# Hybrid decoder forward pass: state-space mixer, forget-gate attention and feed-forward blocks

A Trainium2 kernel in Tile, and a series of changes to it. Each change is traced through the code, then its result is given.

The kernel runs 256 tokens through a state-space mixer, a feed-forward block, attention with forget gates and a second feed-forward block. `stream` walks all weight blocks in order: the sync queue loads a unit into `wraw`, ScalarE and VectorE split it into a high and a low part, and TensorE forms three products per tile in PSUM. What follows a block is a Python generator in one of three first-in-first-out queues, `urgent`, `mid` and `lazy`. `Flow.pump` advances the heads of these queues by a modelled clock, and `Flow.finish` advances them without looking at it; the clock fixes only the order in which instructions are emitted. Rotating buffers `slot` (15), `tok` (4), `mis` (4), `wraw` (3) and the split tiles (4 each) carry the data, and a tile waits for a slot until an earlier tile's last access is over.

## The inputs

The reference program's inputs, by name, type and shape:

~~~text
x: float32 [1, 256, 2048]
a_norm_w: float32 [1, 2048]
a_in_proj: float32 [1, 2048, 10304]
a_conv_w: float32 [1, 4, 6144]
a_conv_b: float32 [1, 6144]
a_dt_bias: float32 [1, 64]
a_A_log: float32 [1, 64]
a_D: float32 [1, 64]
a_gnorm_w: float32 [1, 4096]
a_out_proj: float32 [1, 4096, 2048]
kv_norm_w: float32 [2048]
w_kvf: float32 [2048, 4112]
b_f: float32 [16]
k_norm_w: float32 [128]
b_norm_w: float32 [1, 2048]
w_q: float32 [1, 2048, 2048]
q_norm_w: float32 [1, 128]
w_o: float32 [1, 2048, 2048]
ffn_norm_w: float32 [2, 2048]
w_gate_up: float32 [2, 2048, 11264]
w_down: float32 [2, 5632, 2048]
~~~

## The kernel

This version passes the check below.

~~~python
from collections import deque
from contextlib import ExitStack
import concourse.bass as bass
import concourse.tile as tile
from concourse import mybir
from concourse.masks import make_identity, make_upper_triangular
from concourse._compat import with_exitstack
F32 = mybir.dt.float32
F32R = mybir.dt.float32r
AF = mybir.ActivationFunctionType
ALU = mybir.AluOpType
AX = mybir.AxisListType
PSUM = bass.MemoryType.PSUM
DRAM = bass.MemoryType.DRAM
P = 128
T = 256
NT = T // P
DM = 2048
KD = DM // P
NB = 512
DI = 4096
G = 8
NH = 64
HPG = NH // G
HD = 64
DFF = 5632
NFB = DFF // NB
AH = 16
EPS = 1e-6
SCALE = 128.0 ** -0.5
BIG = 1e30
KT = 4
WARM = 9
RAW = 3
SPL = 4
LAT = 0.3
STEP = 1.3
AHEAD = (4.0, 4.0, 4.0)
C_AN, C_F0, C_KV, C_BN, C_F1 = 0, 16, 32, 48, 64
C_GN = 80
C_QW, C_KW = 112, 113
C_CW = 114
NCOLS = C_CW + 48 * 5
R_DTB, R_AL, R_D, R_BF = 0, 64, 128, 192
NROWS = 208
class Do(tuple):
    def __add__(self, other):
        return Do(tuple(self) + tuple(other))
def E(us):
    return Do((("E", us, None),))
def V(us):
    return Do((("V", us, None),))
def A(us, table=None):
    return Do((("A", us, table),))
def Q(us):
    return Do((("Q", us, None),))
EXP, SILU = "exp", "silu"
SYNC = object()
EVAC = object()
class Task:
    def __init__(self, gen, queue, ready=0.0):
        self.gen, self.queue, self.ready = gen, queue, ready
        self.done, self.evac, self.sync, self.on, self.last = False, False, False, None, "E"
class Flow:
    def __init__(self):
        self.urgent, self.mid, self.lazy = deque(), deque(), deque()
        self.at = {"E": 0.0, "A": 0.0, "V": 0.0, "Q": 0.0}
        self.table, self.current = None, None
    def spawn(self, gen, queue=None):
        q = self.urgent if queue is None else queue
        t = Task(gen, q, max(self.at["E"], self.current.ready if self.current else 0.0))
        q.append(t)
        return t
    def work(self, eng, us, ready=0.0, table=None):
        if table is not None and table != self.table:
            self.table = table
            us += 1.3
        self.at[eng] = max(self.at[eng], ready) + us
        return self.at[eng]
    def advance(self, t):
        outer, self.current = self.current, t
        t.sync = False
        try:
            v = next(t.gen)
            if isinstance(v, Task):
                t.on = v
            elif v is SYNC:
                t.sync = True
            elif v is EVAC:
                t.evac = True
            else:
                for eng, us, table in v:
                    t.ready = self.work(eng, us, t.ready + (0.0 if eng == t.last else LAT), table)
                    t.last = eng
        except StopIteration:
            t.done = t.evac = True
        self.current = outer
    def waits(self, t):
        if t.on is not None and t.on.done:
            t.ready = max(t.ready, t.on.ready)
            t.on = None
        return t.on is not None
    def pump(self):
        for q, ahead in ((self.urgent, AHEAD[0]), (self.mid, AHEAD[1]), (self.lazy, AHEAD[2])):
            while q:
                t = q[0]
                now = self.at["E"]
                if t.done:
                    q.popleft()
                elif self.waits(t) or t.ready > now + (-LAT if t.sync else ahead):
                    break
                elif max(self.at["A"], self.at["V"]) > now + ahead:
                    return
                else:
                    self.advance(t)
    def finish(self, t, evac=False):
        while not (t.evac if evac else t.done):
            first = t.queue[0]
            if first.done:
                t.queue.popleft()
            elif self.waits(first):
                self.finish(first.on)
            else:
                self.advance(first)
class Slot:
    def __init__(self):
        self.tile, self.task = None, None
class Unit:
    def __init__(self, blk, kg, src, width, pieces):
        self.blk, self.kg, self.src, self.width, self.pieces = blk, kg, src, width, pieces
        self.raw = None
class Block:
    def __init__(self, xs, done, fills=None, wcol=None):
        self.xs, self.done, self.fills, self.wcol = xs, done, fills, wcol
        self.units, self.ps, self.task = [], None, None
@with_exitstack
def kernel_body(ctx: ExitStack, tc: tile.TileContext, xT_d, x_d, cols_d, rows_d, wdt_d, win_d,
                     wout_d, gu0_d, dn0_d, wq_d, wk_d, wf_d, wv_d, wo_d, gu1_d, dn1_d, out_d):
    nc = tc.nc
    ctx.enter_context(tc.manual_schedule())
    const = ctx.enter_context(tc.tile_pool(name="const", bufs=1))
    slots = ctx.enter_context(tc.tile_pool(name="slots", bufs=15))
    wraw = ctx.enter_context(tc.tile_pool(name="wraw", bufs=RAW))
    wspl = ctx.enter_context(tc.tile_pool(name="wspl", bufs=SPL))
    work = ctx.enter_context(tc.tile_pool(name="work", bufs=4))
    phase = ctx.enter_context(tc.tile_pool(name="phase", bufs=1))
    small = ctx.enter_context(tc.tile_pool(name="small", bufs=4))
    acc = ctx.enter_context(tc.tile_pool(name="acc", bufs=4, space=PSUM))
    mis = ctx.enter_context(tc.tile_pool(name="mis", bufs=4, space=PSUM))
    dram = ctx.enter_context(tc.tile_pool(name="dram", bufs=1, space=DRAM))
    uid = [0]
    def nm(s):
        uid[0] += 1
        return f"{s}_{uid[0]}"
    def slot(shape, dtype=F32, name="sl"):
        return slots.tile(shape, dtype, tag="slot", name=nm(name))
    def bank(shape):
        return mis.tile(shape, F32, tag="mis", name=nm("mis"))
    def tok(name):
        return work.tile([P, NB], F32, tag="tok", name=nm(name))
    def tiny(width, name):
        return small.tile([P, width], F32, tag=f"{name}{width}", name=nm(name))
    flow = Flow()
    spawn = flow.spawn
    def split_hi(hi, src, scal=None):
        if scal is None:
            nc.scalar.copy(out=hi, in_=src)
        else:
            nc.scalar.activation(hi, src, AF.Copy, scale=scal)
    def split_lo(hi, lo, src, scal=None):
        if scal is None:
            nc.vector.tensor_tensor(out=lo, in0=src, in1=hi.bitcast(F32), op=ALU.subtract)
        else:
            nc.vector.scalar_tensor_tensor(out=lo, in0=src, scalar=scal, in1=hi.bitcast(F32),
                                           op0=ALU.mult, op1=ALU.subtract)
    def split(hi, lo, src, scal=None):
        split_hi(hi, src, scal)
        split_lo(hi, lo, src, scal)
    cols = const.tile([P, NCOLS], F32, name="cols")
    rows = const.tile([P, NROWS], F32, name="rows")
    nc.sync.dma_start(out=cols, in_=cols_d)
    table = const.tile([P, 8], F32, name="table")
    nc.vector.memset(table, 0.0)
    nc.scalar.copy(out=table, in_=table)
    ident = const.tile([P, P], F32, name="ident")
    make_identity(nc, ident)
    triu = const.tile([P, P], F32, name="triu")
    make_upper_triangular(nc, triu)
    ones = const.tile([P, P], F32, name="ones")
    nc.gpsimd.memset(ones, 1.0)
    mhalf = const.tile([P, 4], F32, name="mhalf")
    nc.gpsimd.memset(mhalf, -0.5)
    amask = const.tile([P, 2, P], F32, name="amask")
    nc.gpsimd.memset(amask, 0.0)
    nc.gpsimd.affine_select(out=amask[:, 1, :], in_=amask[:, 1, :], compare_op=ALU.is_ge, fill=-BIG,
                            base=0, pattern=[[-1, P]], channel_multiplier=1)
    h = const.tile([P, NT, DM], F32, name="h")
    def col(i):
        return cols[:, i:i + 1]
    blocks = []
    def wide(xs, src, done, fills=None, wcol=None):
        b = Block(xs, done, fills, wcol)
        for kg in range(len(xs)):
            b.units.append(Unit(b, kg, src[kg].rearrange("p (k n) -> p k n", n=NB), NB, [[0, 1], [2, 3]]))
        blocks.append(b)
    def narrow(xs, src, width, done, wcol=None):
        b = Block(xs, done, None, wcol)
        b.units.append(Unit(b, 0, src, width, [list(range(KT * len(xs)))]))
        blocks.append(b)
    def slot_of(s):
        flow.finish(s.task)
        return s.tile
    def load(u, apart=False, before=None):
        n = sum(len(p) for p in u.pieces)
        u.raw = wraw.tile([P, n, u.width], F32, tag="wraw", name=nm("wraw"))
        for ks in u.pieces if apart else [range(n)]:
            if before is not None:
                before(ks)
            nc.sync.dma_start(out=u.raw[:, ks[0]:ks[-1] + 1, :], in_=u.src[:, ks[0]:ks[-1] + 1, :])
    def split_piece(u, ks):
        n = len(ks)
        us = n * u.width / 1024
        ready = flow.work("V", 1.14 * us, flow.work("A", 0.95 * us, flow.at["E"]) + LAT)
        hi = wspl.tile([P, n, u.width], F32R, tag="whi", name=nm("whi"))
        lo = wspl.tile([P, n, u.width], F32R, tag="wlo", name=nm("wlo"))
        raw = u.raw[:, ks[0]:ks[0] + n, :]
        wcol = u.blk.wcol
        if wcol is None:
            split(hi, lo, raw)
        elif u.width == NB:
            for i, k in enumerate(ks):
                split(hi[:, i, :], lo[:, i, :], raw[:, i, :], col(wcol + u.kg * KT + k))
        else:
            nc.vector.tensor_tensor(out=raw, in0=raw, in1=cols[:, wcol:wcol + n].unsqueeze(2).to_broadcast([P, n, u.width]),
                                    op=ALU.mult)
            split(hi, lo, raw)
        return hi, lo, ready
    def stream(pre_load, pre_split):
        pieces = [(u, ks) for b in blocks for u in b.units for ks in u.pieces]
        units = [u for b in blocks for u in b.units]
        parts = {}
        loaded = [0]
        def load_to(n):
            while loaded[0] < min(n, len(units)):
                i = loaded[0]
                if i in pre_load:
                    pre_load[i]()
                load(units[i], i < 2, load_x0 if i == 0 else None)
                loaded[0] += 1
        def split_to(n):
            for i in range(len(parts), min(n, len(pieces))):
                u, ks = pieces[i]
                if i in pre_split:
                    pre_split[i]()
                parts[i] = split_piece(u, ks)
                if ks is u.pieces[-1]:
                    load_to(units.index(u) + 1 + RAW)
        load_to(RAW)
        split_to(SPL - 1)
        held = deque()
        for i, (u, ks) in enumerate(pieces):
            b = u.blk
            nk = KT * len(b.xs)
            split_to(i + SPL)
            hi, lo, ready = parts[i]
            flow.work("E", 0.0, ready)
            if u.width < NB:
                psT = bank([u.width, T])
                for k in ks:
                    s = slot_of(b.xs[k // KT])
                    xh, xl = s[:, 0, k % KT, :], s[:, 1, k % KT, :]
                    nc.tensor.matmul(psT, lhsT=hi[:, k, :], rhs=xh, start=k == 0, stop=False)
                    nc.tensor.matmul(psT, lhsT=lo[:, k, :], rhs=xh, start=False, stop=False)
                    nc.tensor.matmul(psT, lhsT=hi[:, k, :], rhs=xl, start=False, stop=k == nk - 1)
                flow.work("E", 0.33 * len(ks))
                b.task = spawn(b.done(psT))
                continue
            if b.ps is None:
                held.append(b)
                if len(held) > 2:
                    flow.finish(held.popleft().task, evac=True)
                b.ps = [acc.tile([P, u.width], F32, tag="acc", name=nm("acc")) for _ in range(NT)]
            last = u is b.units[-1] and ks is u.pieces[-1]
            order = [(j, t) for j in range(len(ks)) for t in range(NT)]
            if last:
                order = [(j, t) for t in range(NT) for j in range(len(ks))]
            for n, (j, t) in enumerate(order):
                k = u.kg * KT + ks[j]
                s = slot_of(b.xs[k // KT])
                xh = s[:, 0, k % KT, t * P:(t + 1) * P]
                xl = s[:, 1, k % KT, t * P:(t + 1) * P]
                nc.tensor.matmul(b.ps[t], lhsT=xh, rhs=hi[:, j, :], start=k == 0, stop=False)
                nc.tensor.matmul(b.ps[t], lhsT=xh, rhs=lo[:, j, :], start=False, stop=False)
                nc.tensor.matmul(b.ps[t], lhsT=xl, rhs=hi[:, j, :], start=False, stop=k == nk - 1)
                if n % 2 == 1:
                    flow.work("E", STEP)
                    flow.pump()
            if last:
                b.task = spawn(b.done(b.ps))
                if b.fills is not None:
                    b.fills.task = b.task
        for q in (flow.urgent, flow.mid, flow.lazy):
            while q:
                flow.finish(q[-1])
                q.popleft()
    def rsqrt_of(ss, n, width):
        ms = tiny(width, "ms")
        nc.vector.tensor_scalar(out=ms, in0=ss, scalar1=1.0 / n, scalar2=EPS, op0=ALU.mult, op1=ALU.add)
        r = tiny(width, "rs")
        nc.gpsimd.tensor_tensor(out=r, in0=ms, in1=mhalf[:, :width], op=ALU.pow)
        return r
    def sumsq(src, out1):
        nc.scalar.activation(tok("junk"), src, AF.Square, accum_out=out1)
    def to_slot(dst, src, wcol):
        s = dst.tile = slot([P, 2, KT, T], F32R, "xT")
        for half in range(2):
            ps = bank([P, 2, T])
            for f in range(2):
                for t in range(NT):
                    nc.tensor.transpose(ps[:, f, t * P:(t + 1) * P], src(t, 2 * half + f), ident)
            yield E(0.43)
            if wcol is None:
                split(s[:, 0, 2 * half:2 * half + 2, :], s[:, 1, 2 * half:2 * half + 2, :], ps)
                yield A(0.48) + V(0.6)
            else:
                for f in range(2):
                    k = 2 * half + f
                    split_hi(s[:, 0, k, :], ps[:, f, :], col(wcol + k))
                for f in range(2):
                    k = 2 * half + f
                    split_lo(s[:, 0, k, :], s[:, 1, k, :], ps[:, f, :], col(wcol + k))
                yield A(0.72) + V(0.8)
    def h_slot(dst, j, wcol):
        yield from to_slot(dst, lambda t, f: h[:, t, (4 * j + f) * P:(4 * j + f + 1) * P],
                           None if wcol is None else wcol + 4 * j)
    def softplus(v, n):
        tmp = tok("sp")
        av, u, z, z2 = (tmp[:, i * P:i * P + n] for i in range(4))
        nc.vector.scalar_tensor_tensor(out=av, in0=v, scalar=-1.0, in1=v, op0=ALU.mult, op1=ALU.max)
        nc.scalar.activation(u, av, AF.Exp, scale=-1.0)
        yield V(0.15) + A(0.15, EXP)
        nc.vector.tensor_scalar(out=av, in0=u, scalar1=2.0, scalar2=None, op0=ALU.add)
        nc.vector.reciprocal(out=av, in_=av)
        nc.vector.tensor_tensor(out=z, in0=u, in1=av, op=ALU.mult)
        nc.vector.tensor_tensor(out=z2, in0=z, in1=z, op=ALU.mult)
        yield V(1.0)
        q = av
        m = 8
        nc.vector.tensor_scalar(out=q, in0=z2, scalar1=1.0 / (2 * m + 1), scalar2=None, op0=ALU.mult)
        for k in range(m - 1, 0, -1):
            nc.vector.scalar_tensor_tensor(out=q, in0=q, scalar=1.0 / (2 * k + 1), in1=z2, op0=ALU.add, op1=ALU.mult)
            if k % 3 == 0:
                yield V(0.6)
        nc.vector.scalar_tensor_tensor(out=q, in0=q, scalar=1.0, in1=z, op0=ALU.add, op1=ALU.mult)
        nc.vector.tensor_scalar(out=v, in0=v, scalar1=0.0, scalar2=None, op0=ALU.max)
        nc.vector.scalar_tensor_tensor(out=v, in0=q, scalar=2.0, in1=v, op0=ALU.mult, op1=ALU.add)
        yield V(0.6)
    def out_stage(xs, w_d, wcol):
        ss = const.tile([P, NT, 4], F32, name=nm("ss"))
        nxt = [Slot() for _ in range(4)]
        r = [None]
        def done(j):
            def run(ps):
                for t in range(NT):
                    hb = h[:, t, j * NB:(j + 1) * NB]
                    nc.vector.tensor_tensor(out=hb, in0=hb, in1=ps[t], op=ALU.add)
                    yield V(0.6)
                yield EVAC
                yield SYNC
                yield from h_slot(nxt[j], j, wcol)
                for t in range(NT):
                    sumsq(h[:, t, j * NB:(j + 1) * NB], ss[:, t, j:j + 1])
                    yield A(0.6)
                if j == 3:
                    tot = tiny(NT, "tot")
                    nc.vector.tensor_reduce(out=tot, in_=ss, axis=AX.X, op=ALU.add)
                    r[0] = rsqrt_of(tot, DM, NT)
            return run
        for j in range(4):
            wide(xs, w_d[j], done(j), nxt[j])
        return nxt, r
    def ffn_up(xs, r, gu_d):
        acts = [Slot() for _ in range(NFB)]
        sg = {}
        def gate(nb):
            def run(ps):
                sg[nb] = []
                for t in range(NT):
                    s = tok("sg")
                    nc.scalar.activation(s, ps[t], AF.Silu, scale=r[0][:, t:t + 1])
                    sg[nb].append(s)
                    yield A(0.6, SILU)
            return run
        def up(nb):
            def run(ps):
                s = sg[nb]
                for t in range(NT):
                    nc.vector.scalar_tensor_tensor(out=s[t], in0=ps[t], scalar=r[0][:, t:t + 1], in1=s[t],
                                                   op0=ALU.mult, op1=ALU.mult)
                    yield V(0.66)
                yield EVAC
                yield SYNC
                yield from to_slot(acts[nb], lambda t, f: s[t][:, f * P:(f + 1) * P], None)
            return run
        for nb in range(NFB):
            wide(xs, gu_d[2 * nb], gate(nb))
            wide(xs, gu_d[2 * nb + 1], up(nb), acts[nb])
        return acts
    ssm = phase.tile([P, 8, NH], F32, tag="c2", name="ssm")
    dt, a_t, acum = ssm[:, 0:2, :], ssm[:, 2:4, :], ssm[:, 4:6, :]
    aneg, ea = ssm[:, 6, :], ssm[:, 7, :]
    acT_d = dram.tile([NH, T], F32, name="acT_d")
    rstd = const.tile([P, NT], F32, name="rstd")
    xs1 = [Slot() for _ in range(4)]
    xraw = [None] * 4
    def load_x(kg):
        if kg % 2 == 0:
            xraw[kg] = slot([P, 2, KT, T], F32, "xraw")
            xraw[kg + 1] = xraw[kg]
        if kg > 0:
            nc.sync.dma_start(out=xraw[kg][:, kg % 2], in_=xT_d[:, kg * KT:(kg + 1) * KT, :])
    def load_x0(ks):
        nc.sync.dma_start(out=xraw[0][:, 0, ks[0]:ks[-1] + 1], in_=xT_d[:, ks[0]:ks[-1] + 1, :])
    def split_x(kg):
        def run():
            s = xs1[kg].tile = slot([P, 2, KT, T], F32R, "xT")
            for k in range(KT):
                split(s[:, 0, k, :], s[:, 1, k, :], xraw[kg][:, kg % 2, k, :], col(C_AN + kg * KT + k))
                yield A(0.4) + V(0.4)
        xs1[kg].task = spawn(run())
        return xs1[kg].task
    def stats():
        sq = [slot([P, 2, KT, T], F32, "sq") for _ in range(2)]
        for kg in range(4):
            nc.scalar.activation(sq[kg // 2][:, kg % 2], xraw[kg][:, kg % 2], AF.Square)
            yield A(0.95)
        red = tok("red").rearrange("p (a t) -> p a t", t=T)
        for a in range(2):
            nc.vector.tensor_reduce(out=red[:, a], in_=sq[a].rearrange("p g k t -> p t (g k)"), axis=AX.X, op=ALU.add)
            yield V(2.2)
        yield SYNC
        ps = bank([P, NT, 2])
        for t in range(NT):
            for a in range(2):
                nc.tensor.matmul(ps[:, t, :], lhsT=red[:, a, t * P:(t + 1) * P], rhs=ones[:, 0:2],
                                 start=a == 0, stop=a == 1)
        ms = tiny(NT, "ms")
        nc.vector.tensor_scalar(out=ms, in0=ps[:, :, 0], scalar1=1.0 / DM, scalar2=EPS, op0=ALU.mult, op1=ALU.add)
        nc.gpsimd.tensor_tensor(out=rstd, in0=ms, in1=mhalf[:, :NT], op=ALU.pow)
        yield E(0.5) + V(0.1) + Q(0.96)
    def late_loads():
        nc.sync.dma_start(out=rows, in_=rows_d.partition_broadcast(P))
    x_v = x_d.rearrange("(t p) d -> p t d", p=P)
    def dt_done(psT):
        ps = yield from turn(psT, NH)
        for t in range(NT):
            nc.vector.scalar_tensor_tensor(out=dt[:, t], in0=ps[:, t], scalar=rstd[:, t:t + 1],
                                           in1=rows[:, R_DTB:R_DTB + NH], op0=ALU.mult, op1=ALU.add)
        spawn(decay(), flow.mid)
        yield V(0.3)
    def turn(psT, n):
        raw = tok("nar")
        nc.scalar.copy(out=raw[:n, :T], in_=psT)
        yield A(0.3)
        yield EVAC
        yield SYNC
        ps = bank([P, NT, n])
        for t in range(NT):
            nc.tensor.transpose(ps[:, t, :], raw[:n, t * P:(t + 1) * P], ident[:n, :n])
        yield E(0.2)
        return ps
    def decay():
        yield from softplus(dt.rearrange("p t h -> p (t h)"), NT * NH)
        nc.scalar.activation(aneg, rows[:, R_AL:R_AL + NH], AF.Exp)
        for t in range(NT):
            nc.vector.scalar_tensor_tensor(out=a_t[:, t], in0=dt[:, t], scalar=-1.0, in1=aneg, op0=ALU.mult, op1=ALU.mult)
        yield A(0.15, EXP) + V(0.3)
        yield SYNC
        psa = bank([P, NT, NH])
        for t in range(NT):
            nc.tensor.matmul(psa[:, t, :], lhsT=triu, rhs=a_t[:, t, :], start=True, stop=True)
        psT = bank([P, T])
        for t in range(NT):
            nc.tensor.matmul(psT[:NH, t * P:(t + 1) * P], lhsT=a_t[:, t, :], rhs=triu, start=True, stop=True)
        yield E(0.6)
        nc.scalar.copy(out=acum, in_=psa)
        nc.scalar.activation(ea, acum[:, 1, :], AF.Exp)
        acT = tok("acT")
        nc.scalar.copy(out=acT[:NH, :T], in_=psT[:NH, :])
        nc.gpsimd.dma_start(out=acT_d, in_=acT[:NH, :T])
        yield A(0.9, EXP)
    def conv_block(ps, blk0, dst):
        u = []
        for t in range(NT):
            ut = tok("u")
            nc.scalar.activation(ut, ps[t], AF.Copy, scale=rstd[:, t:t + 1])
            u.append(ut)
            yield A(0.57)
        yield EVAC
        yield SYNC
        pt = [None, None]
        for half in range(2):
            pt[half] = bank([P, 2, T])
            for f in range(2):
                for t in range(NT):
                    nc.tensor.transpose(pt[half][:, f, t * P:(t + 1) * P],
                                        u[t][:, (2 * half + f) * P:(2 * half + f + 1) * P], ident)
            yield E(0.43)
        for f in range(2):
            for half in range(2):
                i = 2 * half + f
                w = C_CW + 5 * (blk0 + i)
                nc.scalar.activation(dst[:, i, :], pt[half][:, f, :], AF.Identity, scale=col(w + 3), bias=col(w + 4))
            yield A(0.9)
            for s in (1, 2, 3):
                for half in range(2):
                    i = 2 * half + f
                    w = C_CW + 5 * (blk0 + i)
                    nc.vector.scalar_tensor_tensor(out=dst[:, i, s:], in0=pt[half][:, f, :T - s], scalar=col(w + 3 - s),
                                                   in1=dst[:, i, s:], op0=ALU.mult, op1=ALU.add)
                yield V(0.7)
        nc.scalar.activation(dst, dst, AF.Silu)
        yield A(0.95, SILU)
    stat = []
    bc = [None] * 2
    btok = phase.tile([P, G, P], F32, tag="c4", name="btok")
    def bc_done(i):
        def run(ps):
            if i % 2 == 0:
                bc[i // 2] = slot([P, G, T], F32, "bc")
            dst = bc[i // 2][:, 4 * (i % 2):4 * (i % 2) + 4, :]
            yield stat[0]
            yield from conv_block(ps, 32 + 4 * i, dst)
            if i < 2:
                spawn(to_btok(i, dst), flow.mid)
        return run
    def to_btok(i, dst):
        yield SYNC
        pb = bank([P, 4, P])
        for f in range(4):
            nc.tensor.transpose(pb[:, f, :], dst[:, f, 0:P], ident)
        yield E(0.43)
        nc.scalar.copy(out=btok[:, 4 * i:4 * i + 4, :], in_=pb)
        yield A(0.5)
    xs_pair = [None] * 4
    def xs_of(g):
        return xs_pair[g // 2][:, g % 2]
    ssd_task = [None] * G
    def x_done(g):
        def run(ps):
            if g % 2 == 0:
                xs_pair[g // 2] = slot([P, 2, NT, NB], F32, "xs")
            xf = slot([P, 4, T], F32, "xf")
            yield from conv_block(ps, 4 * g, xf)
            spawn(x_back(g, xf), flow.mid)
        return run
    def x_back(g, xf):
        xg = xs_of(g)
        yield SYNC
        for t in range(NT):
            pt = bank([P, 4, P])
            for f in range(4):
                nc.tensor.transpose(pt[:, f, :], xf[:, f, t * P:(t + 1) * P], ident)
            yield E(0.43)
            nc.scalar.copy(out=xg[:, t], in_=pt.rearrange("p f q -> p (f q)"))
            yield A(0.5)
        ssd_task[g] = spawn(ssd(g), flow.lazy)
    def by_head(ap):
        return ap.rearrange("p (h d) -> p h d", d=HD)
    def per_head(ap):
        return ap.unsqueeze(2).to_broadcast([P, HPG, HD])
    def ssd(g):
        hs = slice(g * HPG, (g + 1) * HPG)
        bt, ct = bc[0][:, g], bc[1][:, g]
        xg = xs_of(g)
        e = slot([P, HPG, T], F32, "e")
        nc.gpsimd.dma_start(out=e, in_=acT_d[hs, :].partition_broadcast(P))
        loaded = flow.at["E"] + 7.0
        x2 = slot([P, 3, NB], F32, "x2")
        pc = bank([P, NT, P])
        for c in range(NT):
            nc.tensor.matmul(pc[:, c, :], lhsT=bt[:, c * P:(c + 1) * P], rhs=ct[:, c * P:(c + 1) * P],
                             start=True, stop=True)
        yield E(0.43)
        for c in range(NT):
            nc.vector.tensor_tensor(out=by_head(x2[:, c]), in0=by_head(xg[:, c]), in1=per_head(dt[:, c, hs]), op=ALU.mult)
            yield V(0.6)
        for c in range(NT):
            nc.vector.tensor_tensor(out=by_head(xg[:, c]), in0=by_head(xg[:, c]),
                                    in1=per_head(rows[:, R_D + g * HPG:R_D + (g + 1) * HPG]), op=ALU.mult)
            yield V(0.6)
        cbm = phase.tile([P, NT, P], F32, tag="c15", name=nm("cbm"), bufs=4)
        nc.vector.tensor_tensor(out=cbm, in0=pc, in1=triu.unsqueeze(1).to_broadcast([P, NT, P]), op=ALU.mult)
        yield V(0.33)
        flow.current.ready = max(flow.current.ready, loaded)
        yield SYNC
        for k in range(0, HPG, 2):
            for i in (k, k + 1):
                for c in range(NT):
                    ec = e[:, i, c * P:(c + 1) * P]
                    nc.vector.tensor_scalar(out=ec, in0=ec, scalar1=acum[:, c, g * HPG + i:g * HPG + i + 1], scalar2=0.0,
                                            op0=ALU.subtract, op1=ALU.min)
            yield V(0.8)
        nc.scalar.activation(e, e, AF.Exp)
        yield A(1.8, EXP)
        nc.vector.tensor_tensor(out=by_head(x2[:, 2]), in0=by_head(x2[:, 0]), in1=per_head(e[:, :, P - 1]), op=ALU.mult)
        yield V(0.6)
        for c in range(NT):
            for k in range(0, HPG, 4):
                ec = e[:, k:k + 4, c * P:(c + 1) * P]
                nc.vector.tensor_tensor(out=ec, in0=ec, in1=cbm[:, c, :].unsqueeze(1).to_broadcast([P, 4, P]), op=ALU.mult)
                yield V(0.6)
        yield SYNC
        pst = bank([P, NB])
        nc.tensor.matmul(pst, lhsT=btok[:, g, :], rhs=x2[:, 2], start=True, stop=True)
        yield E(0.85)
        nc.scalar.copy(out=x2[:, 2], in_=pst)
        yield A(0.48)
        for c in range(NT):
            py = bank([P, NB])
            for k in range(HPG):
                nc.tensor.matmul(py[:, k * HD:(k + 1) * HD], lhsT=e[:, k, c * P:(c + 1) * P], rhs=x2[:, c, k * HD:(k + 1) * HD],
                                 start=True, stop=True)
            yield E(1.7)
            nc.vector.tensor_tensor(out=xg[:, c], in0=xg[:, c], in1=py, op=ALU.add)
            yield V(0.6)
        po = bank([P, NB])
        nc.tensor.matmul(po, lhsT=ct[:, P:T], rhs=x2[:, 2], start=True, stop=True)
        yield E(0.85)
        yo = x2[:, 0]
        nc.vector.tensor_tensor(out=by_head(yo), in0=by_head(po), in1=per_head(ea[:, hs]), op=ALU.mult)
        yield V(0.6)
        nc.vector.tensor_tensor(out=xg[:, 1], in0=xg[:, 1], in1=yo, op=ALU.add)
        yield V(0.6)
    ys = [Slot() for _ in range(G)]
    def z_done(g):
        def run(ps):
            if g >= 2:
                yield ys[g - 2].task
            zs = []
            for t in range(NT):
                z = tok("zs")
                nc.scalar.activation(z, ps[t], AF.Silu, scale=rstd[:, t:t + 1])
                zs.append(z)
                yield A(0.57, SILU)
            ys[g].task = spawn(gate_y(g, zs), flow.mid)
        return run
    def gate_y(g, zs):
        yield ssd_task[g if g < 5 else G - 1]
        xg = xs_of(g)
        ssg = tiny(NT, "ssg")
        for t in range(NT):
            nc.vector.tensor_tensor(out=xg[:, t], in0=xg[:, t], in1=zs[t], op=ALU.mult)
            yield V(0.6)
        for t in range(NT):
            nc.scalar.activation(zs[t], xg[:, t], AF.Square, accum_out=ssg[:, t:t + 1])
            yield A(0.6)
        rg = rsqrt_of(ssg, NB, NT)
        yield V(0.08) + Q(0.96)
        for t in range(NT):
            nc.scalar.activation(xg[:, t], xg[:, t], AF.Copy, scale=rg[:, t:t + 1])
            yield A(0.6)
        yield SYNC
        yield from to_slot(ys[g], lambda t, f: xg[:, t, f * P:(f + 1) * P], C_GN + 4 * g)
    def load_h():
        for t in range(NT):
            nc.sync.dma_start(out=h[:, t], in_=x_v[:, t])
    for i in range(2):
        wide(xs1, win_d[i], bc_done(i))
    narrow(xs1, wdt_d, NH, dt_done)
    for i in range(2, 4):
        wide(xs1, win_d[i], bc_done(i))
    for g in range(G):
        wide(xs1, win_d[4 + g], x_done(g))
    for g in range(G):
        wide(xs1, win_d[12 + g], z_done(g))
    xs2, r2 = out_stage(ys, wout_d, C_F0)
    act0 = ffn_up(xs2, r2, gu0_d)
    xsq, r3 = out_stage(act0, dn0_d, None)
    qT, kT, cub, oT = [None] * 2, [None] * 2, [None] * 2, [Slot() for _ in range(4)]
    at = {}
    def qk_done(j, wc, dst):
        def run(ps):
            if dst is qT and j == 0:
                r3sq = at["r3sq"] = phase.tile([P, NT], F32, tag="r3sq", name="r3sq")
                nc.vector.tensor_tensor(out=r3sq, in0=r3[0], in1=r3[0], op=ALU.mult)
                at["r3"] = phase.tile([P, NT], F32, tag="r3", name="r3")
                nc.vector.tensor_copy(out=at["r3"], in_=r3[0])
            if j % 2 == 0:
                dst[j // 2] = slot([P, 8, T], F32, "qkT")
            rr, r3sq = at["r3"], at["r3sq"]
            sqs = []
            for t in range(NT):
                sq = tok("sq")
                nc.scalar.activation(sq, ps[t], AF.Square)
                sqs.append(sq)
                yield A(0.48)
            rs = []
            for t in range(NT):
                s4 = tiny(4, "s")
                nc.vector.tensor_reduce(out=s4, in_=sqs[t].rearrange("p (h d) -> p h d", d=P), axis=AX.X, op=ALU.add)
                nc.vector.tensor_scalar(out=s4, in0=s4, scalar1=r3sq[:, t:t + 1], scalar2=None, op0=ALU.mult)
                rs.append(rsqrt_of(s4, P, 4))
                yield V(0.85) + Q(0.96)
            for t in range(NT):
                nc.vector.tensor_scalar(out=rs[t], in0=rs[t], scalar1=rr[:, t:t + 1], scalar2=None, op0=ALU.mult)
                nc.vector.tensor_tensor(out=sqs[t].rearrange("p (h d) -> p h d", d=P),
                                        in0=ps[t].rearrange("p (h d) -> p h d", d=P),
                                        in1=rs[t].unsqueeze(2).to_broadcast([P, 4, P]), op=ALU.mult)
                yield V(0.75)
            yield EVAC
            yield SYNC
            for t in range(NT):
                pt = bank([P, 4, P])
                for f in range(4):
                    nc.tensor.transpose(pt[:, f, :], sqs[t][:, f * P:(f + 1) * P], ident)
                yield E(0.43)
                nc.scalar.activation(dst[j // 2][:, 4 * (j % 2):4 * (j % 2) + 4, t * P:(t + 1) * P], pt, AF.Copy,
                                     scale=col(wc))
                yield A(0.57)
            if dst is kT:
                at["k", j].done, at["k", j].ready = True, flow.current.ready
            if dst is kT and j == 0:
                for i in (0, 2):
                    at["sm", i] = spawn(softmax(i), flow.lazy)
        return run
    def f_done(psT):
        ps = yield from turn(psT, AH)
        lf = phase.tile([P, NT, AH], F32, tag="lf", name="lf")
        cum = at["cum"] = phase.tile([P, NT, AH], F32, tag="cum", name="cum")
        for t in range(NT):
            nc.vector.scalar_tensor_tensor(out=lf[:, t], in0=ps[:, t], scalar=at["r3"][:, t:t + 1], in1=rows[:, R_BF:R_BF + AH],
                                           op0=ALU.mult, op1=ALU.add)
        spawn(gates(lf, cum), flow.mid)
        yield V(0.2)
    def gates(lf, cum):
        nlf = lf.rearrange("p t h -> p (t h)")
        nc.vector.tensor_scalar(out=nlf, in0=nlf, scalar1=-1.0, scalar2=None, op0=ALU.mult)
        yield from softplus(nlf, NT * AH)
        nc.vector.tensor_scalar(out=nlf, in0=nlf, scalar1=-1.0, scalar2=None, op0=ALU.mult)
        yield SYNC
        pcu = bank([P, NT, AH])
        nc.tensor.matmul(pcu[:, 0, :], lhsT=triu, rhs=lf[:, 0, :], start=True, stop=True)
        nc.tensor.matmul(pcu[:, 1, :], lhsT=ones, rhs=lf[:, 0, :], start=True, stop=False)
        nc.tensor.matmul(pcu[:, 1, :], lhsT=triu, rhs=lf[:, 1, :], start=False, stop=True)
        pcT = bank([P, T])
        nc.tensor.matmul(pcT[:AH, 0:P], lhsT=lf[:, 0, :], rhs=triu, start=True, stop=True)
        nc.tensor.matmul(pcT[:AH, P:T], lhsT=lf[:, 0, :], rhs=ones, start=True, stop=False)
        nc.tensor.matmul(pcT[:AH, P:T], lhsT=lf[:, 1, :], rhs=triu, start=False, stop=True)
        yield E(0.5)
        nc.scalar.copy(out=cum, in_=pcu)
        cuT = tok("cuT")
        nc.scalar.copy(out=cuT[:AH, :T], in_=pcT[:AH, :])
        cuT_d = dram.tile([AH, T], F32, name="cuT_d")
        nc.gpsimd.dma_start(out=cuT_d, in_=cuT[:AH, :T])
        for i in range(2):
            cub[i] = slot([P, 8, T], F32, "cub")
            nc.gpsimd.dma_start(out=cub[i], in_=cuT_d[8 * i:8 * i + 8, :].partition_broadcast(P))
        yield A(0.5)
    PARTS = ((0, slice(0, P)), (1, slice(P, 3 * P)))
    def softmax(h0):
        yield at["k", h0 // 4]
        yield SYNC
        cum = at["cum"]
        if h0 == 0:
            at["cm"] = phase.tile([P, 2, 3 * P], F32, tag="c4", name="cm")
        heads = (h0, h0 + 1)
        cm = {hh: at["cm"][:, hh % 2] for hh in heads}
        pl, mx, sm = {}, {}, {}
        for hh in heads:
            q, k, cb = qT[hh // 8][:, hh % 8], kT[hh // 8][:, hh % 8], cub[hh // 8][:, hh % 8]
            nc.vector.scalar_tensor_tensor(out=cm[hh][:, 0:P], in0=cb[:, 0:P], scalar=cum[:, 0, hh:hh + 1],
                                           in1=amask[:, 1, :], op0=ALU.subtract, op1=ALU.subtract)
            nc.vector.scalar_tensor_tensor(out=cm[hh][:, P:3 * P], in0=cb, scalar=cum[:, 1, hh:hh + 1],
                                           in1=amask.rearrange("p a s -> p (a s)"), op0=ALU.subtract, op1=ALU.subtract)
            pl[hh] = bank([P, 3 * P])
            nc.tensor.matmul(pl[hh][:, 0:P], lhsT=q[:, 0:P], rhs=k[:, 0:P], start=True, stop=True)
            nc.tensor.matmul(pl[hh][:, P:3 * P], lhsT=q[:, P:T], rhs=k, start=True, stop=True)
            yield V(0.6) + E(0.65)
        for hh in heads:
            nc.vector.scalar_tensor_tensor(out=cm[hh], in0=pl[hh], scalar=SCALE, in1=cm[hh], op0=ALU.mult, op1=ALU.subtract)
            mx[hh], sm[hh] = tiny(2, "mx"), tiny(2, "sm")
            for b, sl in PARTS:
                nc.vector.tensor_reduce(out=mx[hh][:, b:b + 1], in_=cm[hh][:, sl], axis=AX.X, op=ALU.max, negate=True)
            yield V(1.0)
            for b, sl in PARTS:
                nc.scalar.activation(cm[hh][:, sl], cm[hh][:, sl], AF.Exp, bias=mx[hh][:, b:b + 1],
                                     accum_out=sm[hh][:, b:b + 1])
            yield A(0.65, EXP)
        for hh in heads:
            nc.vector.reciprocal(out=sm[hh], in_=sm[hh])
            for b, sl in PARTS:
                nc.vector.tensor_scalar(out=cm[hh][:, sl], in0=cm[hh][:, sl], scalar1=sm[hh][:, b:b + 1], scalar2=None,
                                        op0=ALU.mult)
            yield V(0.55)
        yield SYNC
        pp = {}
        for hh in heads:
            pp[hh] = bank([P, 3, P])
            for i in range(3):
                nc.tensor.transpose(pp[hh][:, i, :], cm[hh][:, i * P:(i + 1) * P], ident)
            yield E(0.32)
            at["pT", hh] = phase.tile([P, 3, P], F32, tag="c15", name=nm("pT"), bufs=4)
            nc.scalar.copy(out=at["pT", hh], in_=pp[hh])
            yield A(0.37)
    def v_done(j):
        def run(ps):
            v = slot([P, NT, NB], F32, "v")
            for t in range(NT):
                nc.scalar.activation(v[:, t], ps[t], AF.Copy, scale=at["r3"][:, t:t + 1])
                yield A(0.57)
            oT[j].task = spawn(values(j, v), flow.mid)
        return run
    def values(j, v):
        s = oT[j].tile = slot([P, 2, KT, T], F32R, "oT")
        yield SYNC
        for i in range(4):
            hh = 4 * j + i
            yield at["sm", hh - hh % 2]
            yield SYNC
            pT = at["pT", hh]
            po = bank([P, T])
            vs = [v[:, t, i * P:(i + 1) * P] for t in range(NT)]
            nc.tensor.matmul(po[:, 0:P], lhsT=vs[0], rhs=pT[:, 0, :], start=True, stop=True)
            nc.tensor.matmul(po[:, P:T], lhsT=vs[0], rhs=pT[:, 1, :], start=True, stop=False)
            nc.tensor.matmul(po[:, P:T], lhsT=vs[1], rhs=pT[:, 2, :], start=False, stop=True)
            if hh % 2 == 1 and hh + 3 < AH:
                at["sm", hh + 3] = spawn(softmax(hh + 3), flow.lazy)
            yield E(0.64)
            split(s[:, 0, i, :], s[:, 1, i, :], po)
            yield A(0.4) + V(0.4)
    for j in range(4):
        at["k", j] = Task(None, None)
    for j in range(4):
        wide(xsq, wq_d[j], qk_done(j, C_QW, qT), wcol=C_BN)
    narrow(xsq, wf_d, AH, f_done, C_KV)
    for kind, j in ("k0", "v0", "k1", "v1", "k2", "k3", "v2", "v3"):
        j = int(j)
        if kind == "k":
            wide(xsq, wk_d[j], qk_done(j, C_KW, kT), wcol=C_KV)
        else:
            wide(xsq, wv_d[j], v_done(j), wcol=C_KV)
    xs4, r4 = out_stage(oT, wo_d, C_F1)
    act1 = ffn_up(xs4, r4, gu1_d)
    out_v = out_d.rearrange("(t p) d -> p t d", p=P)
    def final(j):
        def run(ps):
            cs = slice(j * NB, (j + 1) * NB)
            for t in range(NT):
                nc.vector.tensor_tensor(out=h[:, t, cs], in0=h[:, t, cs], in1=ps[t], op=ALU.add)
                nc.sync.dma_start(out=out_v[:, t, cs], in_=h[:, t, cs])
                yield V(0.6)
        return run
    for j in range(4):
        wide(act1, dn1_d[j], final(j))
    pre_load = {i: (lambda i=i: load_x(i)) for i in range(4)}
    pre_load[5] = late_loads
    pre_load[12] = load_h
    pre_split = {0: lambda: flow.advance(split_x(0)), 1: lambda: flow.advance(xs1[0].task),
                 2: lambda: flow.finish(xs1[0].task)}
    for i in range(1, 4):
        pre_split[2 * i + 1] = lambda i=i: flow.finish(split_x(i))
    pre_split[8] = lambda: stat.append(spawn(stats()))
    blocks[0].units[0].pieces = [[0], [1], [2, 3]]
    warm = bank([P, P])
    for _ in range(WARM):
        nc.tensor.matmul(warm, lhsT=ident, rhs=ident, start=True, stop=True)
    stream(pre_load, pre_split)
def _blocks(w):
    import numpy as np
    k, n = w.shape
    w = w.reshape(k // 512, KT, P, n // NB, NB)
    return np.ascontiguousarray(w.transpose(3, 0, 2, 1, 4)).reshape(n // NB, k // 512, P, KT * NB)
def _narrow(w):
    import numpy as np
    k, n = w.shape
    return np.ascontiguousarray(w.reshape(k // P, P, n).transpose(1, 0, 2))
def _cols(v):
    return v.reshape(-1, P).T
def _layout(i):
    import numpy as np
    i = {k: np.asarray(v) for k, v in i.items()}
    x = i["x"][0]
    w_in = i["a_in_proj"][0]
    z, xx, b, c, dtw = np.split(w_in, [DI, 2 * DI, 2 * DI + 1024, 2 * DI + 2048], axis=1)
    cw = np.concatenate([i["a_conv_w"][0], i["a_conv_b"]], axis=0)
    cw = cw.reshape(5, 48, P).transpose(2, 1, 0).reshape(P, 240)
    cols = np.concatenate([_cols(i["a_norm_w"][0]), _cols(i["ffn_norm_w"][0]), _cols(i["kv_norm_w"]),
                           _cols(i["b_norm_w"][0]), _cols(i["ffn_norm_w"][1]), _cols(i["a_gnorm_w"][0]),
                           _cols(i["q_norm_w"][0]), _cols(i["k_norm_w"]), cw], axis=1)
    rows = np.concatenate([i["a_dt_bias"][0], i["a_A_log"][0], i["a_D"][0], i["b_f"]])
    def gu(w):
        g, u = _blocks(w[:, :DFF]), _blocks(w[:, DFF:])
        return np.stack([g, u], axis=1).reshape(2 * NFB, 4, P, KT * NB)
    kvf = i["w_kvf"]
    return {
        "xT": np.ascontiguousarray(x.T.reshape(KD, P, T).transpose(1, 0, 2)),
        "x": x,
        "cols": cols,
        "rows": rows,
        "wdt": _narrow(dtw),
        "win": np.concatenate([_blocks(b), _blocks(c), _blocks(xx), _blocks(z)], axis=0),
        "wout": _blocks(i["a_out_proj"][0]),
        "gu0": gu(i["w_gate_up"][0]),
        "dn0": _blocks(i["w_down"][0]),
        "wq": _blocks(i["w_q"][0]),
        "wk": _blocks(kvf[:, :DM]),
        "wf": _narrow(kvf[:, 2 * DM:]),
        "wv": _blocks(kvf[:, DM:2 * DM]),
        "wo": _blocks(i["w_o"][0]),
        "gu1": gu(i["w_gate_up"][1]),
        "dn1": _blocks(i["w_down"][1]),
    }
def kernel(**inputs):
    import numpy as _np
    import concourse.bacc as _bacc
    import concourse.tile as _tile
    from concourse import mybir as _mybir
    from concourse.bass_utils import run_bass_kernel_spmd as _run
    nc = _bacc.Bacc("TRN2", target_bir_lowering=False, num_devices=1, dynamic_dma_scratch_size=4096)
    arrays, args = {}, []
    for name, a in _layout(inputs).items():
        a = _np.ascontiguousarray(a)
        arrays[f"in_{name}_dram"] = a
        args.append(nc.dram_tensor(f"in_{name}_dram", a.shape, _mybir.dt.from_np(a.dtype), kind="ExternalInput").ap())
    args.append(nc.dram_tensor("out_0_dram", (T, DM), _mybir.dt.float32, kind="ExternalOutput").ap())
    with _tile.TileContext(nc) as tc:
        kernel_body(tc, *args)
    r = _run(nc, [arrays], core_ids=[0])
    return r.results[0]["out_0_dram"].reshape(1, T, DM)
~~~

## The check

Each version is built for the chip and then run in the instruction-level simulator with its race detector on. The run must end, and the outputs must be finite and agree with the reference within bounds. A version can fail by a data race (a PSUM bank conflict among them), a semaphore race, a deadlock, NaN or inf, wrong values, a read of memory that it has not written, or a refusal by the build. The simulator fills memory that was never written with NaN and refuses most reads of bytes that still belong to an earlier tile. Tile gives a tile its slot at its first write; tiles of one tag take their slots in the order in which the code first writes them, while other ready work may be reordered; a deadlock over slots is found when the kernel is built.

## Change 1, to the kernel above

~~~diff
--- before.py
+++ after.py
@@ -60,7 +60,7 @@
 class Task:
     def __init__(self, gen, queue, ready=0.0):
         self.gen, self.queue, self.ready = gen, queue, ready
-        self.done, self.evac, self.sync, self.on, self.last = False, False, False, None, "E"
+        self.done, self.evac, self.sync, self.on = False, False, False, None
 class Flow:
     def __init__(self):
         self.urgent, self.mid, self.lazy = deque(), deque(), deque()
@@ -90,8 +90,7 @@
                 t.evac = True
             else:
                 for eng, us, table in v:
-                    t.ready = self.work(eng, us, t.ready + (0.0 if eng == t.last else LAT), table)
-                    t.last = eng
+                    t.ready = self.work(eng, us, t.ready, table) + LAT
         except StopIteration:
             t.done = t.evac = True
         self.current = outer
@@ -107,7 +106,7 @@
                 now = self.at["E"]
                 if t.done:
                     q.popleft()
-                elif self.waits(t) or t.ready > now + (-LAT if t.sync else ahead):
+                elif self.waits(t) or t.ready > now + (0.0 if t.sync else ahead):
                     break
                 elif max(self.at["A"], self.at["V"]) > now + ahead:
                     return
@@ -220,7 +219,7 @@
     def split_piece(u, ks):
         n = len(ks)
         us = n * u.width / 1024
-        ready = flow.work("V", 1.14 * us, flow.work("A", 0.95 * us, flow.at["E"]) + LAT)
+        flow.work("V", 1.14 * us, flow.work("A", 0.95 * us, flow.at["E"]) + LAT)
         hi = wspl.tile([P, n, u.width], F32R, tag="whi", name=nm("whi"))
         lo = wspl.tile([P, n, u.width], F32R, tag="wlo", name=nm("wlo"))
         raw = u.raw[:, ks[0]:ks[0] + n, :]
@@ -234,7 +233,7 @@
             nc.vector.tensor_tensor(out=raw, in0=raw, in1=cols[:, wcol:wcol + n].unsqueeze(2).to_broadcast([P, n, u.width]),
                                     op=ALU.mult)
             split(hi, lo, raw)
-        return hi, lo, ready
+        return hi, lo
     def stream(pre_load, pre_split):
         pieces = [(u, ks) for b in blocks for u in b.units for ks in u.pieces]
         units = [u for b in blocks for u in b.units]
@@ -262,8 +261,7 @@
             b = u.blk
             nk = KT * len(b.xs)
             split_to(i + SPL)
-            hi, lo, ready = parts[i]
-            flow.work("E", 0.0, ready)
+            hi, lo = parts[i]
             if u.width < NB:
                 psT = bank([u.width, T])
                 for k in ks:
~~~

The change drops per-engine latency tracking from `Flow.advance`, adds `LAT` after every step, lets `SYNC` tasks start `LAT` earlier, and stops advancing the modelled E clock to split completion. Two things are to be checked: whether `gates` has set both `cub` entries before `softmax(0)` reads them, and whether every `mis` bank wait is met by readers emitted earlier on their engines.

`f_done` stands before `qk_done(0, C_KW, kT)` in `flow.urgent`, and only `q[0]` is advanced, so `gates` is in `flow.mid` before that key task takes a step; `softmax(0)` is spawned at its end. `flow.mid` is otherwise empty, drained through `gate_y(7)` by `slot_of` for `wout_d`. Up to the `SYNC` in `gates` the model charges 10.1 us of query tasks, 0.5 of `f_done`, 4.4 of `softplus` with its table switch and 24 times `LAT`: 22.2. The E clock gains 5.28 for `wf_d` and 16 × `STEP` = 20.8 before the key task exists, whose own chain then charges 8.08 and 12 × `LAT`, 11.7. `cub` is set first.

Each queue has only its head in progress. `conv_block` holds two `mis` banks, `to_btok` or `x_back` one, a pending `psT` or `ssd` one. `decay` holds two beside `conv_block`, and every `ssd` comes after it. Later `qk_done` and `values` hold one each and `softmax` two. The sum never passes four, so a bank's readers are emitted before its next writer.

Verdict: it passes the check.

Result: the version passed the check.

## Change 2, to the kernel above

~~~diff
--- before.py
+++ after.py
@@ -220,7 +220,7 @@
     def split_piece(u, ks):
         n = len(ks)
         us = n * u.width / 1024
-        ready = flow.work("V", 1.14 * us, flow.work("A", 0.95 * us, flow.at["E"]) + LAT)
+        flow.work("V", 1.14 * us, flow.work("A", 0.95 * us, flow.at["E"]) + LAT)
         hi = wspl.tile([P, n, u.width], F32R, tag="whi", name=nm("whi"))
         lo = wspl.tile([P, n, u.width], F32R, tag="wlo", name=nm("wlo"))
         raw = u.raw[:, ks[0]:ks[0] + n, :]
@@ -234,7 +234,7 @@
             nc.vector.tensor_tensor(out=raw, in0=raw, in1=cols[:, wcol:wcol + n].unsqueeze(2).to_broadcast([P, n, u.width]),
                                     op=ALU.mult)
             split(hi, lo, raw)
-        return hi, lo, ready
+        return hi, lo
     def stream(pre_load, pre_split):
         pieces = [(u, ks) for b in blocks for u in b.units for ks in u.pieces]
         units = [u for b in blocks for u in b.units]
@@ -262,8 +262,7 @@
             b = u.blk
             nk = KT * len(b.xs)
             split_to(i + SPL)
-            hi, lo, ready = parts[i]
-            flow.work("E", 0.0, ready)
+            hi, lo = parts[i]
             if u.width < NB:
                 psT = bank([u.width, T])
                 for k in ks:
~~~

The change makes `split_piece` return only `hi` and `lo`, so `stream` no longer advances the modelled E clock to the time a split is ready. Two things are to be checked: whether `gates` still sets both `cub` entries before `softmax(0)` reads them, and whether each `tok` and `mis` slot wait depends only on instructions emitted earlier on the waiting engine.

`softmax(0)` is spawned at the end of the first key task, and `gates` by `f_done`, which stands before that task in `flow.urgent`. Removing `flow.work("E", 0.0, ready)` takes away only jumps of the clock; E still gains 5.28 us for `wf_d` and 16 × 1.3 = 20.8 before the key task is spawned. Ahead of the `SYNC` in `gates` stand 10.1 us of query work, 0.5 of `f_done`, 4.4 of `softplus` with its table switch and at most 24 `LAT`: 22.2. `mid` is pumped before `lazy`, so `cub` is filled first.

In `tok`, the head of `urgent` holds two tiles at most and `decay` or `gates` one. In the z blocks `z_done(g)` yields `ys[g - 2].task`, so that group's Squares are emitted and one older pair stands beside the new one: four. In `mis`, `conv_block` holds two, `x_back` and `ssd` one each; `softmax` holds two, `qk_done` and `values` one each: four. Both pools hold no more than their slots, so each wait looks back to emitted instructions.

Verdict: it passes the check.

Result: the version passed the check.

## Change 3, to the kernel above

~~~diff
--- before.py
+++ after.py
@@ -205,7 +205,8 @@
         blocks.append(b)
     def narrow(xs, src, width, done, wcol=None):
         b = Block(xs, done, None, wcol)
-        b.units.append(Unit(b, 0, src, width, [list(range(KT * len(xs)))]))
+        nk, step = KT * len(xs), NB // width
+        b.units.append(Unit(b, 0, src, width, [list(range(a, min(a + step, nk))) for a in range(0, nk, step)]))
         blocks.append(b)
     def slot_of(s):
         flow.finish(s.task)
@@ -221,19 +222,22 @@
         n = len(ks)
         us = n * u.width / 1024
         ready = flow.work("V", 1.14 * us, flow.work("A", 0.95 * us, flow.at["E"]) + LAT)
+        raw = u.raw[:, ks[0]:ks[0] + n, :]
+        wcol = u.blk.wcol
+        if u.width < NB:
+            both = wspl.tile([P, n, 2, u.width], F32R, tag="whi", name=nm("whi"))
+            if wcol is not None:
+                nc.vector.tensor_tensor(out=raw, in0=raw, op=ALU.mult,
+                                        in1=cols[:, wcol + ks[0]:wcol + ks[0] + n].unsqueeze(2).to_broadcast([P, n, u.width]))
+            split(both[:, :, 0, :], both[:, :, 1, :], raw)
+            return both, None, ready
         hi = wspl.tile([P, n, u.width], F32R, tag="whi", name=nm("whi"))
         lo = wspl.tile([P, n, u.width], F32R, tag="wlo", name=nm("wlo"))
-        raw = u.raw[:, ks[0]:ks[0] + n, :]
-        wcol = u.blk.wcol
         if wcol is None:
             split(hi, lo, raw)
-        elif u.width == NB:
+        else:
             for i, k in enumerate(ks):
                 split(hi[:, i, :], lo[:, i, :], raw[:, i, :], col(wcol + u.kg * KT + k))
-        else:
-            nc.vector.tensor_tensor(out=raw, in0=raw, in1=cols[:, wcol:wcol + n].unsqueeze(2).to_broadcast([P, n, u.width]),
-                                    op=ALU.mult)
-            split(hi, lo, raw)
         return hi, lo, ready
     def stream(pre_load, pre_split):
         pieces = [(u, ks) for b in blocks for u in b.units for ks in u.pieces]
@@ -265,15 +269,16 @@
             hi, lo, ready = parts[i]
             flow.work("E", 0.0, ready)
             if u.width < NB:
-                psT = bank([u.width, T])
-                for k in ks:
+                if b.ps is None:
+                    b.ps = bank([2 * u.width, T])
+                for j, k in enumerate(ks):
+                    both = hi[:, j].rearrange("p a n -> p (a n)")
                     s = slot_of(b.xs[k // KT])
-                    xh, xl = s[:, 0, k % KT, :], s[:, 1, k % KT, :]
-                    nc.tensor.matmul(psT, lhsT=hi[:, k, :], rhs=xh, start=k == 0, stop=False)
-                    nc.tensor.matmul(psT, lhsT=lo[:, k, :], rhs=xh, start=False, stop=False)
-                    nc.tensor.matmul(psT, lhsT=hi[:, k, :], rhs=xl, start=False, stop=k == nk - 1)
-                flow.work("E", 0.33 * len(ks))
-                b.task = spawn(b.done(psT))
+                    nc.tensor.matmul(b.ps, lhsT=both, rhs=s[:, 0, k % KT, :], start=k == 0, stop=False)
+                    nc.tensor.matmul(b.ps, lhsT=both, rhs=s[:, 1, k % KT, :], start=False, stop=k == nk - 1)
+                flow.work("E", 0.22 * len(ks))
+                if ks is u.pieces[-1]:
+                    b.task = spawn(b.done(b.ps))
                 continue
             if b.ps is None:
                 held.append(b)
@@ -454,19 +459,21 @@
     def dt_done(psT):
         ps = yield from turn(psT, NH)
         for t in range(NT):
-            nc.vector.scalar_tensor_tensor(out=dt[:, t], in0=ps[:, t], scalar=rstd[:, t:t + 1],
-                                           in1=rows[:, R_DTB:R_DTB + NH], op0=ALU.mult, op1=ALU.add)
+            for part, add in ((0, rows[:, R_DTB:R_DTB + NH]), (1, dt[:, t])):
+                nc.vector.scalar_tensor_tensor(out=dt[:, t], in0=ps[:, t, part], scalar=rstd[:, t:t + 1],
+                                               in1=add, op0=ALU.mult, op1=ALU.add)
         spawn(decay(), flow.mid)
         yield V(0.3)
     def turn(psT, n):
         raw = tok("nar")
-        nc.scalar.copy(out=raw[:n, :T], in_=psT)
+        nc.scalar.copy(out=raw[:2 * n, :T], in_=psT)
         yield A(0.3)
         yield EVAC
         yield SYNC
-        ps = bank([P, NT, n])
-        for t in range(NT):
-            nc.tensor.transpose(ps[:, t, :], raw[:n, t * P:(t + 1) * P], ident[:n, :n])
+        ps = bank([P, NT, 2, n])
+        for t in range(NT):
+            nc.tensor.transpose(ps[:, t].rearrange("p a n -> p (a n)"), raw[:2 * n, t * P:(t + 1) * P],
+                                ident[:2 * n, :2 * n])
         yield E(0.2)
         return ps
     def decay():
@@ -729,8 +736,9 @@
         lf = phase.tile([P, NT, AH], F32, tag="lf", name="lf")
         cum = at["cum"] = phase.tile([P, NT, AH], F32, tag="cum", name="cum")
         for t in range(NT):
-            nc.vector.scalar_tensor_tensor(out=lf[:, t], in0=ps[:, t], scalar=at["r3"][:, t:t + 1], in1=rows[:, R_BF:R_BF + AH],
-                                           op0=ALU.mult, op1=ALU.add)
+            for part, add in ((0, rows[:, R_BF:R_BF + AH]), (1, lf[:, t])):
+                nc.vector.scalar_tensor_tensor(out=lf[:, t], in0=ps[:, t, part], scalar=at["r3"][:, t:t + 1],
+                                               in1=add, op0=ALU.mult, op1=ALU.add)
         spawn(gates(lf, cum), flow.mid)
         yield V(0.2)
     def gates(lf, cum):
~~~

The change cuts narrow blocks into pieces, packs their high and low weight parts into one `both` stationary operand, and sums the two halves after `turn`. Two things are to be checked: whether `b.ps` keeps one unbroken accumulation group across the pieces of `wdt_d`, and whether the `part` halves in `dt_done` and `f_done` match the row order of `both` through `turn`.

For `wdt_d`, `step` is 512 // 64 = 8, so sixteen `ks` become two pieces; for `wf_d` it is 32, so one piece. `b.ps` is allocated only while it is `None`, and `start=k == 0` and `stop=k == nk - 1` use the block's own `k`, so 32 matmuls form one group. Between the pieces `stream` reaches `continue` without `flow.pump()`. The bank belongs to `b.ps` alone, and by the Trainium skill's page "PSUM — Partial Sum Buffer" a `first_mm` clears bits only in the bank it writes. The group stays whole.

Column `a * width + i` of `both` is the high part for `a` 0 and the low part for `a` 1. The stationary columns become rows of `b.ps`: 128 for `wdt_d`, 32 for `wf_d`, which is what `raw[:2 * n, :T]` takes. The transposes put them in `ps[:, t]` in the same order. Part 0 adds the bias row and writes `dt[:, t]` or `lf[:, t]`; part 1 adds that result. The halves are summed once, with one bias.

Verdict: it passes the check.

Result: the version passed the check.

## Change 4, to the kernel above

~~~diff
--- before.py
+++ after.py
@@ -90,8 +90,7 @@
                 t.evac = True
             else:
                 for eng, us, table in v:
-                    t.ready = self.work(eng, us, t.ready + (0.0 if eng == t.last else LAT), table)
-                    t.last = eng
+                    t.ready = self.work(eng, us, t.ready, table) + LAT
         except StopIteration:
             t.done = t.evac = True
         self.current = outer
~~~

The change makes `Flow.advance` add `LAT` after every modelled step instead of only where the engine differs from the task's last one. Two things are to be checked: whether `softmax(0)` is advanced only after `gates` has filled `cub`, and whether the `zs` tiles in `tok` are released by instructions emitted before the writes that wait for their slots.

`f_done` is ahead of the first key task in `flow.urgent`, so `gates` enters `flow.mid` before that task's first step, and `softmax(0)` enters `flow.lazy` at its last. With `LAT` after every step, the query work still open (10.1 us), `f_done` (0.5) and `gates` up to its `SYNC` (4.4 with the table switch) take 24 steps: 15.0 + 7.2 = 22.2 us. The E clock gains 5.28 for `wf_d` and 8 pieces × 2 × 1.3 = 20.8 before the key task exists, which then charges 8.08 more of its own. After its `SYNC`, `gates` emits its matmuls and sets `cub` in the step after them, and `mid` is served before `lazy`.

The last access to `zs[t]` is the `AF.Square` in `gate_y`. `z_done(g)` yields `ys[g - 2].task` before `tok("zs")`, so that group's two Squares are emitted before the new writes; with pair `g - 1` this makes four of four. `ssd` takes no `tok` tile, `conv_block` tasks precede `z_done` in `flow.urgent`, and `sumsq` runs only after `wout_d` has used `ys[7]`. No write waits for a later instruction.

Verdict: it passes the check.

Result: the version passed the check.
